# A change to a kernel

A Trainium2 kernel in raw Bass. Each change is traced through the code before it is run; then its result is given, and at the end why.

## The inputs

From the reference program:

~~~python
D_MODEL = 1024
BATCH = 1
SEQ = 512
DEPTH = 1
H_A = 8
DQK_A = D_MODEL // 16
DV_A = D_MODEL // 8
QK_A = H_A * DQK_A
V_A = H_A * DV_A
CHUNK = 64
CONV_K = 4
H_B = 8
HD_B = D_MODEL // 8
W_B = H_B * HD_B
QBLK = 128
D_FF = 4 * D_MODEL
EPS = 1e-6
IN_SIZES = (QK_A, QK_A, V_A, V_A, H_A, H_A, W_B, W_B, W_B, D_MODEL, D_MODEL)
IN_COLS = sum(IN_SIZES)
N_MIXERS = 2
RMS_EPS = 1e-6
GN_EPS = 1e-6
NEG_INF = -1e30
NSA_HEADS = 16
NSA_HEAD_DIM = 64
NSA_KV_GROUPS = 4
NSA_Q_PER_GROUP = NSA_HEADS // NSA_KV_GROUPS
NSA_WIDTH = NSA_HEADS * NSA_HEAD_DIM
NSA_KV_WIDTH = NSA_KV_GROUPS * NSA_HEAD_DIM
CMP_BLOCK = 32
CMP_STRIDE = 16
CMP_HIDDEN = 256
SLC_BLOCK = 64
SLC_TOPN = 16
SLC_Q_BLOCK = 32
WIN_SIZE = 512
WIN_Q_BLOCK = 128
FORCED_SCORE = 1e3
NSA_PROJ = NSA_WIDTH + 6 * NSA_KV_WIDTH + 3 * NSA_HEADS + 3 * NSA_WIDTH
REL_BUCKETS = 32
REL_MAX_DIST = 128
RET_HEADS = 4
RET_QK_DIM = 256
RET_V_DIM = 512
RET_QK_WIDTH = RET_HEADS * RET_QK_DIM
RET_CHUNK = 128
def setup_inputs(seed=0):
    out = dict(first_inputs(seed))
    for name, value in second_inputs(seed + 1).items():
        if name != "x":
            out[name + "_2"] = value
    return out
def setup_inputs(seed=0):
    import zlib
    import numpy as np
    out = dict(_drawn_inputs(seed))
    spreads = {}
    factors = {'b_gate': 8.0, 'sb_q_norm_g': 3.121, 'sb_k_norm_g': 2.911, 'nsa_cmp_k_pos_2': 2.681}
    for name, (base, spread) in spreads.items():
        noise = np.random.default_rng([zlib.crc32(name.encode()), seed]).standard_normal(out[name].shape)
        drawn = base * np.exp(spread * noise) if base else spread * noise
        out[name] = __import__('jax').numpy.asarray(drawn.astype(out[name].dtype))
    for name, factor in factors.items():
        out[name] = (out[name] * factor).astype(out[name].dtype)
    return out
~~~

## The kernel

This version passes the check below. Parts that the changes do not touch are left out, as marked.

~~~python
from contextlib import ExitStack
import numpy as np
import concourse.bass as bass
from concourse import mybir
ALU = mybir.AluOpType
ACT = mybir.ActivationFunctionType
AX_X = mybir.AxisListType.X
F32 = mybir.dt.float32
F32R = mybir.dt.float32r
P = 128
S = 512
D = 1024
TB = S // P
KT = D // P
SLAB = 256
WIDE = 512
HALF_K = KT // 2
# ... lines 18 to 20 left out
EPS = 1e-6
HA = 8
# ... lines 23 to 26 left out
HN = 16
# ... lines 28 to 33 left out
BUCKETS = 32
NEG = -1e30
QA, KA, VA, OA, IF = 0, 512, 1024, 2048, 3072
QB, KB, VB, GA, GB = 3088, 4112, 5136, 6160, 7184
NQ, NKC, NVC, NKS, NVS, NKW, NVW, NG, NZ = 0, 1024, 1280, 1536, 1792, 2048, 2304, 2560, 2608
CAUSAL_AT = (0, 512, 1024, 896)
CAUSAL_W = (512, 384, 256, 128)
# ... lines 41 to 44 left out
V_MIX, V_MLP, V_PRE, V_MNORM, V_CONV, V_BGATE, V_POSK, V_POSV, V_QN, V_KN, V_ROWS = (
    0, 8, 16, 24, 32, 64, 80, 96, 112, 113, 114)
C_ID, C_TRI, C_NEG, C_MIN, C_STRIP, C_VALID, C_ALL = 0, 128, 256, 384, 512, 592, 596
REV = S + P
COPIES = 16
OH_REV, OH_W = 1024, 1024 + REV
VEC_PARTS = (("mix_g", (V_MIX, 8)), ("mlp_g", (V_MLP, 8)), ("pre_g", (V_PRE, 8)),
             ("mnorm_g", (V_MNORM, 8)), ("conv_w", (V_CONV, 32)), ("b_gate", (V_BGATE, 16)),
             ("pos_k", (V_POSK, 16)), ("pos_v", (V_POSV, 16)), ("qn_g", (V_QN, 1)), ("kn_g", (V_KN, 1)))
SYNC_VECS = 5
# ... lines 55 to 74 left out
class Order:
    def __init__(self, eng, sem):
        self.eng, self.sem, self.n, self.shift = eng, sem, 0, 0
    def link(self, ins):
        ins.then_inc(self.sem, 1)
        self.n += 1
        self.eng.wait_ge(self.sem, self.n + self.shift)
def program(nc, a, out):
    with ExitStack() as ctx:
        def sem(name):
            return ctx.enter_context(nc.semaphore(name))
        base = -(-nc.sbuf_base // 64) * 64
        top = [base]
        def sb(name, shape, dt=F32, at=None):
            size = int(np.prod(shape[1:])) * 4
            if at is None:
                at = top[0]
                top[0] += -(-size // 32) * 32
                assert top[0] <= nc.sbuf_usable_end, (name, top[0])
            return nc.alloc_sbuf_tensor_at(name, shape, dt, offset=at)
        x_sb = sb("x_sb", [P, TB, D])
        act_hi = sb("act_hi", [P, KT, S], F32R)
        act_lo = sb("act_lo", [P, KT, S], F32R)
        w_raw = [sb(f"w_raw{i}", [P, KT, SLAB]) for i in range(2)]
        w_hi = [sb(f"w_hi{i}", [P, KT, SLAB], F32R) for i in range(2)]
        w_lo = [sb(f"w_lo{i}", [P, KT, SLAB], F32R) for i in range(2)]
        arena = top[0]
        K16 = 16384
# ... lines 103 to 108 stand in the diff
        q_b = sb("q_b", [P, HB, S], at=arena + 3 * K16)
        k_b = sb("k_b", [P, HB, S], at=arena + 4 * K16)
        v_b = sb("v_b", [P, TB, D], at=arena + K16)
        y_hi = sb("y_hi", [P, KT, S], F32R, at=arena + 3 * K16)
        y_lo = sb("y_lo", [P, KT, S], F32R, at=arena + 4 * K16)
# ... lines 114 to 165 left out
        vec_rows = sb("vec_rows", [V_ROWS, P])
        vec = sb("vec", [P, V_ROWS])
        bif = sb("bif", [32 + HA, 1])
        ones_row = sb("ones_row", [HA, S], at=arena + 3 * K16)
        u_col = sb("u_col", [P, TB, HA])
        ssq = sb("ssq", [P, 4, TB])
        rstd = sb("rstd", [P, 4, TB])
# ... lines 173 to 180 left out
        table = sb("table", [BUCKETS + 1, HN])
# ... lines 182 to 185 left out
        onehot = sb("onehot", [BUCKETS + 1, OH_W], at=t1 + 4096)
        bias_rev_sb = sb("bias_rev_sb", [HN, 640], at=t1 + 4096 + 4 * OH_W)
        bias_fwd_sb = sb("bias_fwd_sb", [P, 8, HN], at=t1 + 4096 + 4 * OH_W + 2560)
# ... lines 189 to 200 left out
        ps_g = ctx.enter_context(nc.psum_tensor("ps_g", [P, 2, 512], F32))
        ps_z = ctx.enter_context(nc.psum_tensor("ps_z", [P, 1536], F32))
        ps_t = ctx.enter_context(nc.psum_tensor("ps_t", [P, 1536], F32))
        ident = cst[:, C_ID:C_ID + P]
        def col(v, k):
            return vec[:, v + k:v + k + 1]
        def row_picker(i, rows_):
# ... lines 208 to 213 stand in the diff
        raw_landed = [sem(f"raw_landed{i}") for i in range(2)]
        hi_done = sem("hi_done")
        lo_done = sem("lo_done")
        tile_ready = sem("tile_ready")
        half_done = sem("half_done")
# ... lines 219 to 224 left out
        vec_t = sem("vec_t")
        vec_ready = sem("vec_ready")
        sq_done = sem("sq_done")
        var_ready = sem("var_ready")
        std_ready = sem("std_ready")
        xn_ready = sem("xn_ready")
        norm_done = sem("norm_done")
        norm_hi = sem("norm_hi")
        norm_lo = sem("norm_lo")
# ... lines 234 to 282 left out
        nsa_in = sem("nsa_in")
        oh_mm = sem("oh_mm")
        oh_cp = sem("oh_cp")
# ... lines 286 to 319 left out
        W, NW = a["w_in"], a["nsa_w_in"]
        slabs = []
        def add(kind, mat, col0, n, row0=0, w=SLAB):
            first = len(slabs)
# ... lines 324 to 338 stand in the diff
        N_GA = add("ga", W, GA, 4)
        N_GB = add("gb", W, GB, 4)
        N_WO = add_wide("wo", a["w_out"], 0, 2)
        N_MLP = len(slabs)
        for quarter in range(4):
            add("up", a["w_up"], quarter * D, 4)
            for p in range(PRODUCTS):
                slabs.append((None, quarter, 0, WIDE, "down", p, None))
        N_NQ = add("nq", NW, NQ, 4)
# ... lines 348 to 357 left out
        N_ZW = add_wide("zw", NW, NZ + 8 * SLAB, 2)
        N_NO = add_wide("no", a["nsa_w_out"], 0, 2)
        N_ALL = len(slabs)
        MLP_SLABS = 4 + PRODUCTS
        SB_CUT = 4
# ... lines 363 to 369 stand in the diff
            return slabs[n][3] // P if slabs[n][4] in FEATURE else TB
        def k_half(n):
            return slabs[n][6]
        def take(kind, bank=None):
            if bank is None:
                bank = (taken[0] + taken[1]) % 2
# ... lines 376 to 400 left out
        tile_of[N_ALL] = len(kinds)
# ... lines 402 to 413 left out
        for kind in kinds:
# ... lines 415 to 427 left out
        def end_tile(n):
            return tile_of[n] + tiles_of(n)
        def bank(t):
            g = bank_of[t]
            return ps_g[:, g, :] if g < 2 else ps_z[:, (g - 2) * 512:(g - 1) * 512]
        def free(t):
            return tile_free[bank_of[t]]
        def wait_tile_free(eng, t):
            eng.wait_ge(free(t), turn_of[t] + 1)
# ... lines 437 to 460 left out
        def slab_view(buf, n):
            if k_half(n) is None and slabs[n][4] != "down":
                return buf[:, :, 0:slabs[n][3]]
            return buf[:].rearrange("p k n -> p (k n)").rearrange("p (k n) -> p k n", n=WIDE)
        def split_hi(act, n):
            if n >= N_ALL:
                return
            b = n % 2
            wait_raw(act, n)
            if n >= 2:
                wait_slab_used(act, n - 2)
            nc.scalar.activation(slab_view(w_hi[b], n), slab_view(raw(n), n), ACT.Copy).then_inc(hi_done, 1)
        def split_lo(dve, n):
            if n >= N_ALL:
                return
            b = n % 2
            dve.wait_ge(hi_done, n + 1)
            nc.vector.tensor_tensor(slab_view(w_lo[b], n), slab_view(raw(n), n),
                                    slab_view(w_hi[b], n).bitcast(F32), ALU.subtract).then_inc(lo_done, 1)
# ... lines 480 to 501 left out
        def mm_half(pe, n, i, first_tile=None, hi=act_hi, lo=act_lo, activation_ready=None):
            t, b, k0 = tile_of[n] + i, n % 2, k_half(n) * HALF_K
            pe.wait_ge(lo_done, n + 1)
            if k_half(n) == 0:
                wait_bank(pe, t)
            m = slice(i * P, (i + 1) * P)
            wh, wl = slab_view(w_hi[b], n), slab_view(w_lo[b], n)
            for k in range(k0, k0 + HALF_K):
                if activation_ready is not None and i == 0:
                    activation_ready(k)
                if first_tile is not None and i == 0:
                    wait_tile_free(pe, first_tile + k)
                for j, (act, w) in enumerate(((hi, wh), (hi, wl), (lo, wh))):
                    mm = nc.tensor.matmul(bank(t), act[:, k, m], w[:, k - k0, :], start=(k == 0 and j == 0),
                                          stop=(k == KT - 1 and j == 2))
            if k_half(n) == 1:
                mm.then_inc(tile_ready, 1)
            elif i == TB - 1:
                mm.then_inc(half_done, 1)
        def mm_slab(pe, n, first_tile=None, hi=act_hi, lo=act_lo, activation_ready=None):
            for i in range(tiles_of(n)):
                if k_half(n) is None:
                    mm_tile(pe, n, i, hi, lo, activation_ready=activation_ready)
                else:
                    mm_half(pe, n, i, first_tile, hi, lo, activation_ready=activation_ready)
# ... lines 527 to 531 left out
        def feature_tiles(pe, n, src, block_ready, between=None, before=None, late=None):
            t0 = norm_tile_of[n]
            def turn(b, ks):
                for k in ks:
                    mm = nc.tensor.transpose(feature_bank(n, k)[:, b * P:(b + 1) * P],
                                             src(b)[:, k * P:(k + 1) * P], ident)
                    if b == TB - 1:
                        mm.then_inc(tile_ready if k < 2 else norm_done, 1)
            for j in range(TB - 1):
                block_ready(j)
                if j == 0 and before is not None:
                    wait_tile_free(pe, tile_of[before])
                    wait_tile_free(pe, tile_of[before] + 1)
                if late is None:
                    turn(j, range(2, KT))
                elif j == 0:
                    turn(j, (2, 3, 5, 6))
                else:
                    if j == 1:
                        turn(j, (2, 3, 5, 6))
                        late()
                        turn(0, (4, 7))
                    turn(j, (4, 7) if j == 1 else range(2, KT))
            if between is not None:
                between()
            for k in (0, 1):
                wait_bank(pe, t0 + k)
                for j in range(TB - 1):
                    turn(j, (k,))
            block_ready(TB - 1)
            turn(TB - 1, range(KT))
# ... lines 563 to 569 stand in the diff
        def tile_done(eng, t):
            eng.wait_ge(tile_ready, t + 1)
        def after_act(eng, t, k):
            eng.wait_ge(ev_act, act_count[t] + k)
        def after_dve(eng, t, k):
            eng.wait_ge(ev_dve, dve_count[t] + k)
        def act_feature_tile(act, n, k, which, gain):
# ... lines 577 to 583 stand in the diff
        def dve_feature_tile(dve, n, k, which, gain):
            t = norm_tile_of[n] + k
# ... lines 586 to 592 stand in the diff
            else:
                ins = nc.vector.scalar_tensor_tensor(act_lo[:, k, :], src, col(gain, k), hi, ALU.mult,
                                                     ALU.subtract)
            ins.then_inc(free(t) if k < 2 else norm_lo, 1)
        def act_evacuate(act, n, i):
            kind, s = slabs[n][4], slabs[n][5]
            t = tile_of[n] + i
# ... lines 600 to 609 left out
            if kind in ("va", "vb"):
                dst = v_a if kind == "va" else v_b
                nc.scalar.copy(dst[:, i, cols], bank(t)[:, 0:slabs[n][3]]).then_inc(done, 1)
            elif kind == "qb":
                dst = q_b[:, f, :] if f < HB else k_b[:, f - HB, :]
                nc.scalar.copy(dst, ps_g[:, g, :]).then_inc(done, 1)
# ... lines 616 to 619 left out
            elif kind == "gb":
# ... lines 621 to 623 left out
                nc.scalar.copy(y_hi[:, f, :], ev_t[:, g, :]).then_inc(ev_act, 1)
# ... lines 625 to 652 left out
            elif kind == "no":
                after_act(act, t, -1)
                nc.scalar.activation(ev_t[:, g, :], bank(t), ACT.Square,
                                     accum_out=ssq_y[:, i, s:s + 1]).then_inc(ev_act, 1)
# ... lines 657 to 665 left out
        def dve_evacuate(dve, order, n, i):
# ... lines 667 to 672 left out
            if kind == "conv":
# ... lines 674 to 678 left out
                for back in (1, 2, 3):
                    w = col(V_CONV, 8 * (3 - back) + f)
                    ins = nc.vector.scalar_tensor_tensor(y[:, back:S], ps[:, 0:S - back], w,
# ... lines 682 to 715 left out
            elif kind == "nz":
# ... lines 717 to 720 left out
                if branch == 0:
                    nc.vector.tensor_tensor(o_a[:, i, c], o_a[:, i, c], e, ALU.mult).then_inc(done, 1)
# ... lines 723 to 740 left out
        def dve_slab(dve, order, n):
# ... lines 742 to 746 left out
            for i in range(tiles_of(n)):
                dve_evacuate(dve, order, n, i)
                if i == 0 and token_major:
                    split_lo(dve, n + 1)
        def act_slab(act, n):
            split_hi(act, n + 1)
# ... lines 753 to 759 stand in the diff
            for p, (j0, j1) in enumerate(NORM_PARTS[which], parts_before(which)):
                for j in range(j0, j1):
                    block_there(j)
                    ins = nc.scalar.activation(xn[j][:], x_sb[:, j, :], ACT.Square,
                                               accum_out=ssq[:, which, j:j + 1])
                ins.then_inc(sq_done, 1)
                act.wait_ge(var_ready, p + 1)
                nc.scalar.activation(rstd[:, which, j0:j1], ssq[:, which, j0:j1],
                                     ACT.Sqrt).then_inc(std_ready, 1)
        def dve_rms(dve, order, which):
            parts, first = NORM_PARTS[which], parts_before(which)
            def mean_square(p):
                if p < len(parts):
                    dve.wait_ge(sq_done, first + p + 1)
                    v = ssq[:, which, parts[p][0]:parts[p][1]]
                    nc.vector.tensor_scalar(v, v, 1.0 / D, EPS, ALU.mult, ALU.add).then_inc(var_ready, 1)
            mean_square(0)
            for p, (j0, j1) in enumerate(parts):
                dve.wait_ge(std_ready, first + p + 1)
                r = rstd[:, which, j0:j1]
                order.link(nc.vector.reciprocal(r, r))
                for j in range(j0, j1):
                    nc.vector.tensor_scalar(xn[j][:], x_sb[:, j, :], rstd[:, which, j:j + 1], None,
# ... lines 783 to 788 stand in the diff
            return prod_count(q, p, i)
        def down_operand(p):
            if p == M6:
                return mix2_parts
            j = 0 if p in (M1, M5, M3) else 1
            half = slice(0, HALF_S) if p in (M1, M2, M3, M7) else slice(HALF_S, S)
# ... lines 795 to 809 left out
        def _(sp):
            def load_slab(n):
                mat, row0, col0, w, _, _, kh = slabs[n]
                b = raw_of[n]
                if raw_before[n] is not None:
                    sp.wait_ge(lo_done, raw_before[n] + 1)
                if kh is not None:
                    src = mat[row0:row0 + HALF_K * P, col0:col0 + w].rearrange("(k p) n -> p k n", p=P)
                    sp.dma_start(slab_view(w_raw[b], n), src).then_inc(raw_landed[b], 16)
                    return
                parts = ((0, 0, 32), (32, HA, w - 32)) if n == N_IF else ((0, 0, w),)
                for at, skip, m in parts:
                    src = mat[row0:row0 + D, col0 + skip:col0 + skip + m]
# ... lines 823 to 835 stand in the diff
                if q == 0:
                    sp.wait_ge(tile_ready, tile_of[N_MLP] - 2)
                else:
                    last_split = {0: M6, 1: M4, 2: M5, 3: M3}[i]
                    sp.wait_ge(lo_done, N_MLP + MLP_SLABS * (q - 1) + 4 + last_split + 1)
                    if i == 0:
                        sp.wait_ge(mixed_w, 4 * q)
                src = down_rows[:, q, i % 2, :, WIDE * (i // 2):WIDE * (i // 2 + 1)]
                sp.dma_start(down_raw[i][:], src).then_inc(down_in[i], 16)
# ... lines 845 to 860 left out
            for n in range(N_NQ, N_ALL):
                if n == N_KC:
                    wait_tile_free(sp, tile_of[N_NQ] - 1)
# ... lines 864 to 869 left out
                if n == N_NO:
                    sp.wait_ge(s_pv, 32)
                    sp.dma_start(gain_bc[:], a["post_gain"].partition_broadcast(P)).then_inc(gain_in, 16)
                load_slab(n)
            out_rows = out.rearrange("(b p) n -> p b n", p=P)
            for b in range(TB):
                sp.wait_ge(out_ready, b + 1)
                sp.dma_start(out_rows[:, b, :], xo[:, b, :]).then_inc(out_done, 16)
            sp.wait_ge(out_done, 16 * TB)
        @block.tensor
        def _(pe):
# ... lines 881 to 914 stand in the diff
                return nc.tensor.matmul(ps_t[at:at + HB, 1024:1536], row_picker(f // 2, HB), ev_t[:, f % 2, :],
                                        start=(f < 2), stop=(f >= 14), skip_group_check=True)
            for h in range(HA):
# ... lines 918 to 925 stand in the diff
                for b in range(TB):
                    at, w = CAUSAL_AT[b], CAUSAL_W[b]
                    for j, q in enumerate((a_q_hi, a_q_lo)):
                        mm = nc.tensor.matmul(ps_z[:, at:at + w], a_keys[:, b * P:(b + 1) * P],
                                              q[:, b * P:S], start=(j == 0), stop=(j == 1))
                mm.then_inc(a_scores, 1)
# ... lines 932 to 939 stand in the diff
                    at, w = CAUSAL_AT[b], CAUSAL_W[b]
                    mm = nc.tensor.matmul(ps_t[:, 512 + b * P:1024], v_a[:, b, h * P:(h + 1) * P],
                                          decay[:, at:at + w], start=(b == 0), stop=(b == TB - 1))
                nc.tensor.matmul(ps_t[0:HA, 1024:1024 + P], row_picker(h, HA), decay[:, 0:P],
# ... lines 944 to 961 left out
            def sb_values(h):
# ... lines 963 to 965 left out
                if h == 0:
                    wait_tile_free(pe, end_tile(N_VB + 3) - 2)
                    wait_tile_free(pe, end_tile(N_VB + 3) - 1)
# ... lines 969 to 1017 left out
            def down_product(q, p):
# ... lines 1019 to 1022 left out
                wh, wl = slab_view(w_hi[n % 2], n), slab_view(w_lo[n % 2], n)
# ... lines 1024 to 1221 left out
            for i in (1, 2, 3):
                mm_half(pe, N_ZW, i)
            for n in range(N_ZW + 1, N_NO):
                mm_slab(pe, n)
            feature_tiles(pe, N_NO, lambda b: o_a[:, b, :],
                          lambda b: wait_tile_free(pe, tile_of[N_NO - 1] + b), before=N_NO - 1)
            for n in range(N_NO, N_NO + 4):
                mm_slab(pe, n, activation_ready=features_ready(pe, n, 3) if n == N_NO else None)
# ... lines 1230 to 1241 stand in the diff
                    act.wait_ge(ev_act, act_count[end_tile(N_QA + 3)])
                else:
                    act.wait_ge(a_scores, h)
                nc.scalar.copy(a_keys[half:half + 64, :], qk_a[half:half + 64, 4 + ft, :])
# ... lines 1246 to 1266 stand in the diff
                if f >= 2:
                    act.wait_ge(a_ssq, f // 2 + f % 2)
                src = q_b[:, f, :] if f < HB else k_b[:, f - HB, :]
                wait_tile_free(act, tile_of[N_QB] + f)
                nc.scalar.activation(ev_t[:, f % 2, :], src, ACT.Square).then_inc(b_sq, 1)
            for h in range(HA):
                n = N_QB + h
# ... lines 1274 to 1292 left out
                nc.scalar.activation(num_sq[:], ps_t[:, 512:1024], ACT.Square).then_inc(a_num, 1)
# ... lines 1294 to 1296 left out
            nc.scalar.activation(rows[2][:], ps_t[0:HA, 1024:1536], ACT.Abs).then_inc(den_abs, 1)
# ... lines 1298 to 1418 left out
            def exps(u):
                act.wait_ge(s_max, u + 1)
                for b in range(TB):
                    p = probs[u % 2][:, ROWS_AT[b]:ROWS_AT[b] + ROWS_W[b]]
                    ins = nc.scalar.activation(p, p, ACT.Exp, bias=rneg[:, u % 2, b:b + 1],
                                               accum_out=rsum[:, u % 2, b:b + 1])
# ... lines 1425 to 1452 left out
            for u in range(32):
# ... lines 1454 to 1456 left out
                nc.scalar.copy(probs_t[:, 0:512], ps_t[:, 0:512]).then_inc(s_ta, 1)
# ... lines 1458 to 1475 left out
            for n in range(N_NO, N_ALL):
                split_hi(act, n + 1)
                for i in range(0 if k_half(n) == 0 else tiles_of(n)):
                    act_evacuate(act, n, i)
                    if n == N_ALL - 1:
                        act.wait_ge(var_ready, parts_before(3) + i + 1)
                        r = rstd[:, 3, i:i + 1]
                        nc.scalar.activation(r, r, ACT.Sqrt).then_inc(std_ready, 1)
# ... lines 1484 to 1502 stand in the diff
                dve.wait_ge(a_qk_hi, h + 1)
                nc.vector.tensor_tensor(a_keys[other, :], qk_a[own, 4 + ft, :],
                                        a_keys[own, :].bitcast(F32), ALU.subtract)
                for to in (own, other):
# ... lines 1507 to 1522 stand in the diff
                    order.link(nc.vector.tensor_tensor(rows[1][:], rows[1][:], rows[0][:], ALU.subtract))
                    order.link(nc.vector.tensor_tensor_scan(rows[2][:], ones_row[:], rows[1][:], 0.0,
                                                            ALU.mult, ALU.add))
                    nc.vector.tensor_tensor(rows[3][:], rows[3][:], rows[2][:], ALU.subtract)\
                        .then_inc(u_ready, 1)
                    dve.wait_ge(u_ready, 1)
                    order.link(nc.vector.tensor_tensor_scan(rows[0][:], rows[3][:], rows[3][:], 0.0,
# ... lines 1530 to 1538 stand in the diff
            for h in range(HA):
                split_lo(dve, N_QB + h + 1)
                dve.wait_ge(a_scores, h + 1)
                dve.wait_ge(a_masked, h + 1)
                nc.vector.scalar_tensor_tensor(decay[:], ps_z[:, 0:CAUSAL], DQK ** -0.5, decay[:], ALU.mult,
                                               ALU.mult).then_inc(a_probs, 1)
                if h < HA - 1:
                    a_lo(h + 1)
            def normalize(h):
                for e, (t, gain) in enumerate(((q_b, gq_s[:]), (k_b, col(V_KN, 0)))):
                    i = bc_load(h, e)
                    dve.wait_ge(bc_in[i % 8], 16 * (i // 8 + 1))
                    nc.vector.scalar_tensor_tensor(t[:, h, :], t[:, h, :], gain, bc[i % 8][:], ALU.mult,
                                                   ALU.mult).then_inc(b_normed, 1)
# ... lines 1553 to 1561 left out
            nc.vector.scalar_tensor_tensor(stats[32:32 + HA, :], ps_t[32:32 + HA, 1024:1536], 1.0 / P,
                                           den_sq[32:32 + HA, :], ALU.mult, ALU.add).then_inc(stat_sums, 1)
            dve.wait_ge(stat_roots, 1)
            nc.vector.reciprocal(stats[:], stats[:]).then_inc(stats_done, 1)
# ... lines 1566 to 1569 left out
            for h in range(HB):
# ... lines 1571 to 1582 left out
                for b in range(TB):
                    zd = ps_z[:, CAUSAL_AT[b]:CAUSAL_AT[b] + P]
                    ins = nc.vector.tensor_tensor(zd, zd, cst[:, C_MIN:C_MIN + P], ALU.min)
# ... lines 1586 to 1701 left out
            def cmp_logits(b):
# ... lines 1703 to 1708 left out
                for gg in range(2):
                    at = 512 * (b % 2) + 4 * gg * 2 * CPAD
                    ins = nc.vector.tensor_tensor(
# ... lines 1712 to 1748 left out
            for b in range(TB):
# ... lines 1750 to 1757 left out
                for e, ps in enumerate(cmp_outputs(b)):
                    ins = nc.vector.tensor_tensor(
# ... lines 1760 to 1763 left out
            for u in range(32):
# ... lines 1765 to 1779 left out
                for c, back in ((0, 1), (1, -1)):
# ... lines 1781 to 1785 left out
                    ins = nc.vector.tensor_tensor(
# ... lines 1787 to 1797 left out
            for b in range(TB):
# ... lines 1799 to 1801 left out
                nc.vector.tensor_scalar(r, r, 1.0 / D, EPS, ALU.mult, ALU.add).then_inc(var_ready, 1)
                dve.wait_ge(std_ready, parts_before(3) + b + 1)
                order.link(nc.vector.reciprocal(r, r))
                wait_tile_free(dve, tile_of[N_ALL - 1] + b)
                nc.vector.scalar_tensor_tensor(xo[:, b, :], y2[:, b, :], r, x_sb[:, b, :],
                                               ALU.mult, ALU.add).then_inc(out_ready, 1)
        @block.gpsimd
        def _(pool):
# ... lines 1810 to 1816 left out
            for name, (r0, k) in VEC_PARTS[SYNC_VECS:]:
                pool.dma_start(vec_rows[r0:r0 + k, :], a[name]).then_inc(vec_in_pool, 16)
            for c in range(2):
                pool.dma_start(bif[32 * c:32 * c + HA, :], a["b_if"][HA * c:HA * (c + 1), :])\
# ... lines 1821 to 1826 stand in the diff
            pool.dma_start(a["bias_fwd"].rearrange("(c p) h -> p c h", p=P), bias_fwd_sb[:])\
                .then_inc(bias_out, 16)
            def load_m(h):
                pool.dma_start(m_bc[h % 2][:], a["m_rows"][h].partition_broadcast(P)).then_inc(m_in[h % 2], 16)
            pool.wait_ge(const_in, 16)
# ... lines 1832 to 1839 left out
            for h in range(HA):
# ... lines 1841 to 1847 left out
                s0, s1, s2, s3 = (decay[:, CAUSAL_AT[b]:CAUSAL_AT[b] + CAUSAL_W[b]] for b in range(TB))
# ... lines 1849 to 1913 left out
            def key_lo(c):
# ... lines 1915 to 1917 left out
                for to in (0, 64):
                    ins = nc.gpsimd.tensor_tensor(k_lo[c % 2][to:to + 64, :], keys[half:half + 64, g // 2, :],
# ... lines 1920 to 1937 left out
DRAM = dict(
# ... lines 1939 to 1942 left out
    mix_g=("norm_mix_g", (8, P)), mlp_g=("norm_mlp_g", (8, P)), pre_g=("pre_norm_gain_2", (8, P)),
# ... lines 1944 to 1948 left out
def build(nc, inputs):
# ... lines 1950 to 1957 left out
    table = np.asarray(inputs["rel_bias_table_2"])
# ... lines 1959 to 1973 left out
~~~

## The check

Each version is built for the chip and then run in the instruction-level simulator with its race detector on. The run must end, and the outputs must be finite and agree with the reference within bounds. A version can fail by a data race, a semaphore race, a deadlock, NaN or inf, wrong values, a read of memory that it has not written, or a refusal by the build. The simulator fills memory that was never written with NaN and refuses most reads of bytes that still belong to an earlier tile.

## Change 1, to the kernel above

~~~diff
--- before.py
+++ after.py
@@ -103,6 +103,7 @@
         top[0] += 6 * K16
         xn = [sb(f"xn{b}", [P, D], at=arena + 2 * K16 + 4096 * b if b < 3
                  else arena + 5 * K16) for b in range(TB)]
+        gain_row = sb("gain_row", [1, D], at=arena + 4 * K16)
         qk_a = sb("qk_a", [P, 8, S], at=arena)
         v_a = sb("v_a", [P, TB, D], at=arena + K16)
         y_f = sb("y_f", [P, 8, S], at=arena + 2 * K16)
@@ -208,6 +209,15 @@
             at = C_STRIP + 39 - i
             return cst[:, at:at + rows_]
         const_in = sem("const_in")
+        gain_row_in = sem("gain_row_in")
+        ones_set = sem("ones_set")
+        gain_spread = sem("gain_spread")
+        first_w_in = sem("first_w_in")
+        first_w_hi = sem("first_w_hi")
+        first_w_lo = sem("first_w_lo")
+        first_t = sem("first_t")
+        first_hi = sem("first_hi")
+        first_lo = sem("first_lo")
         x_in = [sem(f"x_in{b}") for b in range(TB)]
         vec_in = sem("vec_in")
         vec_in_pool = sem("vec_in_pool")
@@ -324,15 +334,16 @@
             for i in range(n):
                 slabs.append((mat, row0, col0 + i * w, w, kind, i, None))
             return first
-        def add_wide(kind, mat, col0, n, row0=0):
+        def add_wide(kind, mat, col0, n, row0=0, s0=0):
             first = len(slabs)
-            for i in range(n):
+            for i in range(s0, s0 + n):
                 for half in range(2):
                     slabs.append((mat, row0 + half * HALF_K * P, col0 + i * WIDE, WIDE, kind, i, half))
             return first
+        N_VA = add_wide("va", W, VA, 1)
+        N_IF = add("if", W, IF, 1, w=P)
         N_QA = add("conv", W, QA, 4)
-        N_IF = add("if", W, IF, 1, w=P)
-        N_VA = add_wide("va", W, VA, 2)
+        N_VA2 = add_wide("va", W, VA, 1, s0=1)
         N_QB = add("qb", W, QB, 8)
         N_VB = add_wide("vb", W, VB, 2)
         N_OA = add("oa", W, OA, 4)
@@ -363,7 +374,7 @@
         FEATURE = {"conv", "if", "ng", "qb", "oa", "ga", "gb", "up", "nq", "nkc", "nvc", "nks", "nkw"}
         BY_ACT = {"norm": 1, "conv": 1, "no": 1, "oa": 1, "ga": 1, "gb": 2, "up": 3, "nz": 1, "zw": 1}
         BY_DVE = {"gb": 1}
-        norm_before = {N_QA, N_MLP, N_NQ, N_NO}
+        norm_before = {N_MLP, N_NQ, N_NO}
         tile_of, norm_tile_of, half_of, kinds = {}, {}, {}, []
         bank_of, turn_of, taken = [], [], [0] * 4
         def tiles_of(n):
@@ -563,7 +574,7 @@
         def features_ready(pe, n, which):
             def wait(k):
                 if k >= 2:
-                    pe.wait_ge(norm_lo, 6 * which + k - 1)
+                    pe.wait_ge(norm_lo, 6 * (which - 1) + k - 1)
                 elif k == 1:
                     wait_tile_free(pe, norm_tile_of[n] + 1)
             return wait
@@ -577,7 +588,7 @@
             if k < 2:
                 tile_done(act, norm_tile_of[n] + k)
             else:
-                act.wait_ge(norm_done, 6 * which + k - 1)
+                act.wait_ge(norm_done, 6 * (which - 1) + k - 1)
             scale = 1.0 if gain is None else col(gain, k)
             nc.scalar.activation(act_hi[:, k, :], feature_bank(n, k), ACT.Copy,
                                  scale=scale).then_inc(ev_act if k < 2 else norm_hi, 1)
@@ -586,7 +597,7 @@
             if k < 2:
                 after_act(dve, t, 1)
             else:
-                dve.wait_ge(norm_hi, 6 * which + k - 1)
+                dve.wait_ge(norm_hi, 6 * (which - 1) + k - 1)
             src, hi = feature_bank(n, k), act_hi[:, k, :].bitcast(F32)
             if gain is None:
                 ins = nc.vector.tensor_tensor(act_lo[:, k, :], src, hi, ALU.subtract)
@@ -753,7 +764,7 @@
             if k_half(n) != 0:
                 for i in range(tiles_of(n)):
                     act_evacuate(act, n, i)
-        NORM_PARTS = (((0, 1), (1, 3), (3, 4)), ((0, 3), (3, 4)), ((0, 3), (3, 4)))
+        NORM_PARTS = (((0, 1), (1, 2), (2, 3), (3, 4)), ((0, 3), (3, 4)), ((0, 3), (3, 4)))
         def parts_before(which):
             return sum(len(parts) for parts in NORM_PARTS[:which])
         def act_rms(act, which, block_there):
@@ -783,6 +794,13 @@
                                             ALU.mult).then_inc(xn_ready, 1)
                     if j == (j0 if which else j1 - 1):
                         mean_square(p + 1)
+        FIRST_BANKS = ((ps_z[:, 1024:1536], ps_t[:, 0:512]), (ps_t[:, 512:1024], ps_t[:, 1024:1536]))
+        def first_bank(b, j):
+            return FIRST_BANKS[j][b % 2]
+        def first_blocks(t, b, j):
+            return t[:, 4 * j:4 * j + 4, b * P:(b + 1) * P]
+        def first_pieces(buf, e):
+            return slab_view(buf, N_VA)[:, 2 * e:2 * e + 2, :]
         def prod_count(q, p, i):
             return 2 * (PRODUCTS * q + p) + i + 1
         def added(q, p, i):
@@ -823,13 +841,17 @@
                     sp.dma_start(w_raw[b][:, :, at:at + m], src.rearrange("(k p) n -> p k n", p=P))\
                         .then_inc(raw_landed[b], 16)
             x_rows = a["x"].rearrange("(b p) n -> p b n", p=P)
-            for b in range(TB):
+            sp.dma_start(x_sb[:, 0, :], x_rows[:, 0, :]).then_inc(x_in[0], 16)
+            first_rows = W[0:HALF_K * P, VA:VA + WIDE].rearrange("(k p) n -> p k n", p=P)
+            sp.dma_start(first_pieces(w_raw[0], 0), first_rows[:, 0:2, :]).then_inc(first_w_in, 16)
+            sp.dma_start(first_pieces(w_raw[0], 1), first_rows[:, 2:4, :]).then_inc(raw_landed[0], 16)
+            for b in range(1, TB):
                 sp.dma_start(x_sb[:, b, :], x_rows[:, b, :]).then_inc(x_in[b], 16)
-            for name, (r0, k) in VEC_PARTS[:SYNC_VECS]:
-                sp.dma_start(vec_rows[r0:r0 + k, :], a[name]).then_inc(vec_in, 16)
-            for n in range(N_MLP):
-                if n == 1:
-                    sp.wait_ge(raw_landed[0], 16)
+            for n in range(1, N_MLP):
+                if n == 2:
+                    sp.wait_ge(first_w_lo, 1)
+                    for name, (r0, k) in VEC_PARTS[:SYNC_VECS]:
+                        sp.dma_start(vec_rows[r0:r0 + k, :], a[name]).then_inc(vec_in, 16)
                 load_slab(n)
             down_rows = a["w_down"].rearrange("(q h k p) n -> p q h k n", h=2, k=HALF_K, p=P)
             def load_down(q, i):
@@ -881,34 +903,70 @@
             def turn_vectors():
                 pe.wait_ge(vec_in, 16 * SYNC_VECS)
                 pe.wait_ge(vec_in_pool, 16 * (len(VEC_PARTS) - SYNC_VECS + 2))
-                nc.tensor.transpose(ps_g[:, 0, 0:V_ROWS], vec_rows[:], ident[0:V_ROWS, 0:V_ROWS])\
+                nc.tensor.transpose(ps_z[:, 1024:1024 + V_ROWS], vec_rows[:], ident[0:V_ROWS, 0:V_ROWS])\
                     .then_inc(vec_t, 1)
-                pe.wait_ge(vec_ready, 1)
-            feature_tiles(pe, N_QA, lambda b: xn[b], lambda b: pe.wait_ge(xn_ready, b + 1), turn_vectors)
+            def bias_rows():
+                pe.wait_ge(nsa_in, 32)
+                nc.tensor.matmul(ps_t[0:HN, 512:1024], table[:], onehot[:, OH_REV:OH_REV + 512],
+                                 start=True, stop=True)
+                nc.tensor.matmul(ps_t[0:HN, 1024:1152], table[:],
+                                 onehot[:, OH_REV + 512:OH_REV + 640], start=True, stop=True)
+                for c in range(8):
+                    mm = nc.tensor.matmul(ps_t[:, 1152 + HN * c:1152 + HN * (c + 1)],
+                                          onehot[:, c * P:(c + 1) * P], table[:], start=True,
+                                          stop=True)
+                mm.then_inc(oh_mm, 1)
+            def first_turns(b):
+                pe.wait_ge(xn_ready, b + 1)
+                for j in range(2):
+                    if b >= 2:
+                        pe.wait_ge(first_lo, 2 * (b - 2) + j + 1)
+                    for k in range(4):
+                        mm = nc.tensor.transpose(first_bank(b, j)[:, k * P:(k + 1) * P],
+                                                 xn[b][:, (4 * j + k) * P:(4 * j + k + 1) * P], ident)
+                    mm.then_inc(first_t, 1)
+            pe.wait_ge(gain_row_in, 16)
+            pe.wait_ge(ones_set, 1)
+            for c in range(2):
+                mm = nc.tensor.matmul(ps_g[:, c, :], ones_row[0:1, 0:P], gain_row[:, c * 512:(c + 1) * 512],
+                                      start=True, stop=True)
+            mm.then_inc(gain_spread, 1)
+            pe.wait_ge(const_in, 16)
+            first_turns(0)
+            pe.wait_ge(first_w_lo, 1)
+            wh, wl = slab_view(w_hi[0], N_VA), slab_view(w_lo[0], N_VA)
+            for b in range(TB):
+                t, m = tile_of[N_VA] + b, slice(b * P, (b + 1) * P)
+                if b == 2:
+                    pe.wait_ge(xn_ready, TB)
+                pe.wait_ge(first_hi, 2 * b + 1)
+                for k in range(HALF_K):
+                    if k == 2:
+                        pe.wait_ge(lo_done, 1)
+                    nc.tensor.matmul(bank(t), act_hi[:, k, m], wh[:, k, :], start=(k == 0), stop=False)
+                    nc.tensor.matmul(bank(t), act_hi[:, k, m], wl[:, k, :], start=False, stop=False)
+                    if k == 0:
+                        pe.wait_ge(first_lo, 2 * b + 1)
+                    mm = nc.tensor.matmul(bank(t), act_lo[:, k, m], wh[:, k, :], start=False, stop=False)
+                    if k == 2 and b < TB - 1:
+                        first_turns(b + 1)
+            mm.then_inc(half_done, 1)
+            for b in range(TB):
+                pe.wait_ge(first_lo, 2 * b + 2)
+                mm_half(pe, N_VA + 1, b)
+            turn_vectors()
+            bias_rows()
+            mm_slab(pe, N_IF)
             for n in range(N_QA, N_QA + 4):
-                mm_slab(pe, n, activation_ready=features_ready(pe, n, 0) if n == N_QA else None)
-                if n == N_QA:
-                    pe.wait_ge(nsa_in, 32)
-                    nc.tensor.matmul(ps_t[0:HN, 512:1024], table[:], onehot[:, OH_REV:OH_REV + 512],
-                                     start=True, stop=True)
-                    nc.tensor.matmul(ps_t[0:HN, 1024:1152], table[:],
-                                     onehot[:, OH_REV + 512:OH_REV + 640], start=True, stop=True)
-                    for c in range(8):
-                        mm = nc.tensor.matmul(ps_t[:, 1152 + HN * c:1152 + HN * (c + 1)],
-                                              onehot[:, c * P:(c + 1) * P], table[:], start=True,
-                                              stop=True)
-                    mm.then_inc(oh_mm, 1)
-            mm_slab(pe, N_IF)
-            mm_slab(pe, N_VA)
-            mm_slab(pe, N_VA + 1)
-            mm_slab(pe, N_VA + 2)
+                mm_slab(pe, n)
+            mm_slab(pe, N_VA2)
             pe.wait_ge(u_ready, 1)
             pe.wait_ge(oh_cp, 2)
             for b in range(TB):
                 mm = nc.tensor.transpose(ps_t[:, 1024 + b * HA:1024 + (b + 1) * HA],
                                          rows[3][:, b * P:(b + 1) * P], ident[0:HA, 0:HA])
             mm.then_inc(u_t, 1)
-            mm_slab(pe, N_VA + 3)
+            mm_slab(pe, N_VA2 + 1)
             def row_square(pe, f):
                 pe.wait_ge(b_sq, f + 1)
                 at = 64 + 32 * (f % 2)
@@ -918,8 +976,8 @@
                 n = N_QB + h
                 if h == 0:
                     pe.wait_ge(u_col_ready, 1)
-                    wait_tile_free(pe, tile_of[N_VA + 3])
-                    wait_tile_free(pe, tile_of[N_VA + 3] + 1)
+                    wait_tile_free(pe, tile_of[N_VA2 + 1])
+                    wait_tile_free(pe, tile_of[N_VA2 + 1] + 1)
                 else:
                     pe.wait_ge(a_probs, h)
                 pe.wait_ge(a_qk, h + 1)
@@ -932,8 +990,8 @@
                 mm_tile(pe, n, 0)
                 pe.wait_ge(a_probs, h + 1)
                 if h == 0:
-                    wait_tile_free(pe, end_tile(N_VA + 3) - 2)
-                    wait_tile_free(pe, end_tile(N_VA + 3) - 1)
+                    wait_tile_free(pe, end_tile(N_VA2 + 1) - 2)
+                    wait_tile_free(pe, end_tile(N_VA2 + 1) - 1)
                 else:
                     pe.wait_ge(a_num, h)
                 for b in range(TB):
@@ -1230,12 +1288,43 @@
         @block.scalar
         def _(act):
             order = Order(act, act_order)
+            act.dma_start(gain_row[:], a["mix_g"].rearrange("(o a) b -> o (a b)", o=1)).then_inc(gain_row_in, 16)
             act.dma_start(cst[:], a["cst"]).then_inc(const_in, 16)
-            act_rms(act, 0, lambda b: act.wait_ge(x_in[b], 16))
-            split_hi(act, 0)
+            act.wait_ge(ones_set, 1)
+            order.link(nc.scalar.activation(ssq[0:1, 0, 0:1], ones_row[0:1, 0:1], ACT.Sqrt))
+            def first_squares(b):
+                act.wait_ge(x_in[b], 16)
+                nc.scalar.activation(xn[b][:], x_sb[:, b, :], ACT.Square,
+                                     accum_out=ssq[:, 0, b:b + 1]).then_inc(sq_done, 1)
+            def first_root(b):
+                act.wait_ge(var_ready, b + 1)
+                nc.scalar.activation(rstd[:, 0, b:b + 1], ssq[:, 0, b:b + 1], ACT.Sqrt).then_inc(std_ready, 1)
+            def first_high(b, j):
+                act.wait_ge(first_t, 2 * b + j + 1)
+                nc.scalar.copy(first_blocks(act_hi, b, j), first_bank(b, j).rearrange("p (k t) -> p k t", t=P))\
+                    .then_inc(first_hi, 1)
+            first_squares(0)
+            first_root(0)
+            act.wait_ge(first_w_in, 16)
+            nc.scalar.copy(first_pieces(w_hi[0], 0), first_pieces(w_raw[0], 0)).then_inc(first_w_hi, 1)
+            act.wait_ge(raw_landed[0], 16)
+            nc.scalar.copy(first_pieces(w_hi[0], 1), first_pieces(w_raw[0], 1)).then_inc(hi_done, 1)
+            first_high(0, 0)
+            first_squares(1)
+            first_root(1)
+            first_high(0, 1)
+            first_squares(2)
+            first_root(2)
+            first_high(1, 0)
+            first_squares(3)
+            first_root(3)
+            first_high(1, 1)
+            first_high(2, 0)
+            split_hi(act, 1)
+            first_high(2, 1)
+            first_high(3, 0)
+            first_high(3, 1)
             act.wait_ge(vec_ready, 1)
-            for k in range(KT):
-                act_feature_tile(act, N_QA, k, 0, V_MIX)
             def a_hi(h):
                 half, ft = 64 * (h % 2), h // 2
                 if h == 0:
@@ -1246,21 +1335,21 @@
                 for to in (0, 64):
                     ins = nc.scalar.copy(a_q_hi[to:to + 64, :], qk_a[half:half + 64, ft, :])
                 ins.then_inc(a_qk_hi, 1)
-            for n in range(N_QA, N_QB):
-                if n != N_IF:
+            for n in range(N_VA, N_QB):
+                if n not in (N_VA, N_IF):
                     split_hi(act, n + 1)
-                if n == N_VA:
+                if n == N_QA:
                     wait_tile_free(act, tile_of[N_IF])
                     order.link(nc.scalar.activation(rows[0][:], rows[2][:], ACT.Abs))
                     order.link(nc.scalar.activation(rows[0][:], rows[0][:], ACT.Exp, scale=-1.0))
                     nc.scalar.activation(rows[0][:], rows[0][:], ACT.Ln, bias=1.0).then_inc(gate_act, 1)
                 for i in range(0 if k_half(n) == 0 else tiles_of(n)):
-                    if n == N_IF - 1 and i == 1:
+                    if n == N_IF - 1 and i == TB - 1:
                         split_hi(act, N_IF + 1)
                     act_evacuate(act, n, i)
-                if n == N_VA + 1:
+                if n == N_VA2:
                     a_hi(0)
-                if n == N_VA + 2:
+                if n == N_QA + 1:
                     act.wait_ge(gate_dve, 1)
                     nc.scalar.activation(rows[1][:], rows[1][:], ACT.Exp, scale=-1.0).then_inc(gate_act, 1)
             def square(f):
@@ -1484,19 +1573,56 @@
         @block.vector
         def _(dve):
             order = Order(dve, dve_order)
-            order.link(nc.vector.memset(ones_row[:], 1.0))
-            dve.wait_ge(const_in, 16)
-            dve_rms(dve, order, 0)
+            nc.vector.memset(ones_row[:], 1.0).then_inc(ones_set, 1)
+            def first_mean(b):
+                dve.wait_ge(sq_done, b + 1)
+                v = ssq[:, 0, b:b + 1]
+                nc.vector.tensor_scalar(v, v, 1.0 / D, EPS, ALU.mult, ALU.add).then_inc(var_ready, 1)
+            def first_normed(b):
+                dve.wait_ge(std_ready, b + 1)
+                r = rstd[:, 0, b:b + 1]
+                order.link(nc.vector.reciprocal(r, r))
+                if b == 0:
+                    dve.wait_ge(gain_spread, 1)
+                nc.vector.scalar_tensor_tensor(xn[b][:], x_sb[:, b, :], r, ps_g[:].rearrange("p a n -> p (a n)"),
+                                               ALU.mult, ALU.mult).then_inc(xn_ready, 1)
+            def first_low(b, j):
+                dve.wait_ge(first_hi, 2 * b + j + 1)
+                nc.vector.tensor_tensor(first_blocks(act_lo, b, j),
+                                        first_bank(b, j).rearrange("p (k t) -> p k t", t=P),
+                                        first_blocks(act_hi, b, j).bitcast(F32), ALU.subtract).then_inc(first_lo, 1)
+            first_mean(0)
+            first_normed(0)
+            dve.wait_ge(first_w_hi, 1)
+            nc.vector.tensor_tensor(first_pieces(w_lo[0], 0), first_pieces(w_raw[0], 0),
+                                    first_pieces(w_hi[0], 0).bitcast(F32), ALU.subtract).then_inc(first_w_lo, 1)
+            first_low(0, 0)
+            first_mean(1)
+            first_normed(1)
+            first_low(0, 1)
+            first_mean(2)
+            first_low(1, 0)
+            first_normed(2)
+            first_mean(3)
+            first_low(1, 1)
+            first_normed(3)
+            first_low(2, 0)
+            first_low(2, 1)
+            first_low(3, 0)
+            dve.wait_ge(lo_done, 1)
+            split_lo(dve, 1)
+            first_low(3, 1)
             dve.wait_ge(vec_t, 1)
-            nc.vector.tensor_copy(vec[:], ps_g[:, 0, 0:V_ROWS]).then_inc(vec_ready, 1)
+            nc.vector.tensor_copy(vec[:], ps_z[:, 1024:1024 + V_ROWS]).then_inc(vec_ready, 1)
             dve.wait_ge(vec_ready, 1)
             order.link(nc.vector.tensor_scalar(gq_s[:], col(V_QN, 0), HD ** -0.5, None, ALU.mult))
             order.link(nc.vector.memset(k_diag[:], 0.0))
             nc.vector.tensor_scalar(mn_q[:], vec[:, V_MNORM:V_MNORM + HA], 0.25, None, ALU.mult)
             order.link(nc.vector.tensor_scalar(half_bg[:], vec[:, V_BGATE:V_BGATE + HA], 0.5, None, ALU.mult))
-            split_lo(dve, 0)
-            for k in range(KT):
-                dve_feature_tile(dve, N_QA, k, 0, V_MIX)
+            dve.wait_ge(oh_mm, 1)
+            nc.vector.tensor_copy(bias_rev_sb[:], ps_t[0:HN, 512:1152]).then_inc(oh_cp, 1)
+            nc.vector.tensor_copy(bias_fwd_sb[:], ps_t[:, 1152:1152 + 8 * HN]
+                                  .rearrange("p (c h) -> p c h", h=HN)).then_inc(oh_cp, 1)
             def a_lo(h):
                 half, ft = 64 * (h % 2), h // 2
                 own, other = slice(half, half + 64), slice(64 - half, 128 - half)
@@ -1507,16 +1633,11 @@
                     ins = nc.vector.tensor_tensor(a_q_lo[to, :], qk_a[own, ft, :],
                                                   a_q_hi[own, :].bitcast(F32), ALU.subtract)
                 ins.then_inc(a_qk, 1)
-            for n in range(N_QA, N_QB):
+            for n in range(N_VA + 1, N_QB):
                 split_lo(dve, n + 1)
                 for i in range(0 if k_half(n) == 0 else tiles_of(n)):
                     dve_evacuate(dve, order, n, i)
                 if n == N_QA:
-                    dve.wait_ge(oh_mm, 1)
-                    nc.vector.tensor_copy(bias_rev_sb[:], ps_t[0:HN, 512:1152]).then_inc(oh_cp, 1)
-                    nc.vector.tensor_copy(bias_fwd_sb[:], ps_t[:, 1152:1152 + 8 * HN]
-                                          .rearrange("p (c h) -> p c h", h=HN)).then_inc(oh_cp, 1)
-                if n == N_VA:
                     wait_tile_free(dve, tile_of[N_IF])
                     dve.wait_ge(gate_act, 1)
                     order.link(nc.vector.tensor_scalar(rows[1][:], rows[2][:], 0.0, None, ALU.min))
@@ -1530,9 +1651,8 @@
                                                             ALU.max, ALU.max))
                     nc.vector.tensor_tensor(rows[1][:], rows[2][:], rows[0][:], ALU.add).then_inc(gate_dve, 1)
                     nc.vector.tensor_scalar(rows[0][:], rows[0][:], -1.0, None, ALU.mult).then_inc(gate_dve, 1)
-                if n == N_VA + 1:
+                if n == N_VA2:
                     a_lo(0)
-                if n == N_VA + 2:
                     dve.wait_ge(u_t, 1)
                     nc.vector.tensor_copy(u_col[:], ps_t[:, 1024:1024 + TB * HA]
                                           .rearrange("p (b h) -> p b h", h=HA)).then_inc(u_col_ready, 1)
@@ -1821,6 +1941,9 @@
                     .then_inc(vec_in_pool, 16)
             pool.dma_start(table[:], a["table"]).then_inc(nsa_in, 16)
             pool.dma_start(onehot[:], a["onehot"]).then_inc(nsa_in, 16)
+            pool.wait_ge(hi_done, 1)
+            nc.gpsimd.tensor_tensor(first_pieces(w_lo[0], 1), first_pieces(w_raw[0], 1),
+                                    first_pieces(w_hi[0], 1).bitcast(F32), ALU.subtract).then_inc(lo_done, 1)
             pool.wait_ge(oh_cp, 2)
             pool.dma_start(a["bias_rev"], bias_rev_sb[:].unsqueeze(1).broadcast_to([HN, COPIES, REV]))\
                 .then_inc(bias_out, 16)
~~~

### Trace

1. Hunks in order.
- `gain_row` [1, 1024] is placed at arena+4*K16.
- Nine semaphores are added.
- `add_wide` gains `s0`. Slabs become VA 0,1; IF 2; QA 3..6; VA2 7,8; QB from 9.
- `norm_before` loses N_QA, and the feature counts use `which - 1`.
- NORM_PARTS[0] gets four parts.
- `first_bank`, `first_blocks` and `first_pieces` are added.
- SP issues x block 0, two pieces of slab 0, x 1..3, slab 1, then the vectors at n == 2.
- PE spreads the gain into `ps_g`, interleaves transposes with slab 0, then runs slab 1, vectors, bias rows, IF, QA and VA2.
- ACT and DVE get hand-scheduled first norms; gate and copy steps move.
- Pool makes the low part of piece 1 of slab 0.

2. Who writes the new gain operand? ACT issues the `gain_row` DMA, and PE waits `gain_row_in` 16 and `ones_set` 1. Both matmuls have K=1, M=128, N=512, one bank each. DVE waits `gain_spread` before its first read. `scalar_tensor_tensor` has x in SBUF and only `ps_g` in PSUM, which fits the one-PSUM-tensor limit in the Trainium skill's PSUM page. `gain_row` overlaps `k_b`, written by QB much later, while `ones_row` (arena+3*K16), `xn[0..2]` (arena+2*K16) and `xn[3]` (arena+5*K16) are apart from it. The space is inside the arena.

3. Does slab 0 overwrite the gain while DVE still reads `ps_g`? The code waits `xn_ready` TB only at b == 2, so tiles 0 and 1 must be in `ps_z`. The assignment is left out. The printed evidence is the h == 0 step: before scores write `ps_z`, PE waits for the first two tiles of the last VA slab, and only after `mm_tile` for the last two, needed for `v_a`. That matches tiles 0,1 in `ps_z` banks 0,1 and tiles 2,3 in `ps_g`. With that order, b=2 starts after all four normed blocks.

4. Transpose banks. b=0: `ps_z` 1024 and `ps_t` 512. b=1: `ps_t` 0 and `ps_t` 1024. b=2 and b=3 reuse them. PE waits `first_lo` 1,2 for b=2 and 3,4 for b=3. Each low waits for its high, so both readers are finished. ACT reads before DVE in each bank, and PE is elsewhere: no bank collision.

5. Deadlock by hand.
- ACT: squares 0, root 0, pieces, high(0,0), squares 1, root 1, high(0,1), squares 2, root 2, high(1,0), squares 3, root 3, high(1,1), high(2,0), split 1, then the rest.
- DVE: mean 0, normed 0, piece 0 low, low(0,0), mean 1, normed 1, low(0,1), mean 2, low(1,0), normed 2, mean 3, low(1,1), normed 3.
- Root 3 needs mean 3, which needs low(1,0), which needs high(1,0), issued before root 3.
- high(1,0) needs turns(1), made by PE at b=0, k=2 after `xn_ready` 2 and `lo_done` 1.
- At b=1, k=2 PE needs `xn_ready` 3, available after low(1,0). At b=2 it needs 4, after low(1,1), whose transposes exist.
- turns(3) needs `first_lo` 4.
- b=3 needs `first_hi` 7, behind split_hi(1), which needs only slab 1's load. Every wait is reachable.

6. Operand readiness. Both `first_hi` and `first_lo` rise in order (b,j), so counts 2b+1 mean (b,0) and 2b+2 mean (b,1). Slab 0 at k=0,1 uses piece 0, covered by `first_w_lo`. At k=2 `lo_done` 1 covers Pool's piece, and `hi_done` 1 behind it covers ACT's. k=4..7 use slab 1 after `first_lo` 2b+2 and `lo_done` 2. `start` is true once per bank, and the last matmul raises `half_done` once.

7. Could the shared `lo_done` be a semaphore race? Pool makes 1. DVE waits for 1 before split_lo(1) makes 2, so the producers are ordered. Only ACT raises `hi_done`. Pool's subtraction touches SBUF only, so no PSUM operand bars it from that engine. SP refills `w_raw[0]` for slab 2 after `first_w_lo` and, by `raw_before`, `lo_done` 1.

8. Removed waits. DVE no longer waits `const_in`, but PE does before the transposes, and `first_hi` carries that order to DVE. PE no longer waits `vec_ready` after `turn_vectors`. It writes `ps_z` 1024 after `first_lo` 8, and the next writer of that bank is the scores, after `a_qk`, later on DVE than the vector copy. The memset of `ones_row` reaches DVE's scan through `gain_spread`. Bias rows write `ps_t` 512..1280 after `first_lo` 8; u transposes wait `oh_cp` 2.

9. Slab loops. ACT at n=1 runs split_hi(2), evacuates tiles 0..2, then split_hi(3) needs slab 1's use, already finished on PE independently. DVE at n=1 runs split_lo(2), and at n=2 split_lo(3) needs `hi_done` 4, met. At n=3 ACT splits 4 and sends `gate_act`. DVE runs the gate after evacuation, and `gate_dve` is awaited by ACT at n=4. At n=7 DVE splits slab 8 and makes a_lo(0) before waiting `u_t`. PE reaches `u_t` after slab 7 and `u_ready`, both available. a_hi(0) waits for conv evacuation through slab 6, past by then.

10. Indices and counts. VA2 has i=1: source VA+512 and `s` = 1, destination columns 512..1023. `sq_done`, `var_ready` and `std_ready` get four increments in norm 0, equal to `parts_before(1)`=4. Feature counts for MLP, NQ and NO start at 0, 6 and 12, matching six increments each without norm 0. `xn_ready` stays at four. The gain is applied once, in `xn`, and the V_MIX feature scaling is gone.

11. Where do `rows` live? The IF tile now lands before conv. The placement of `rows` and conv's scratch is left out, so an alias cannot be decided; no printed line shows one.

12. The forecast is a pass. The riskiest access is slab 0's write into `ps_g` under DVE's gain reads, closed by `pe.wait_ge(xn_ready, TB)` with tiles 2,3 in `ps_g`. The remainder is left-out bank assignment and aliasing.

Verdict before the run: it passes the check (chance of passing: 80 in 100).

### Result

The version passed the check. It also gave the right result on a Trainium2 chip.

## Why change 1 passed

A near version failed with a data race:

~~~text
PsumBankConflict: PSUM bank conflict (core 0): DVE READ(ps_t) and the earlier PE WRITE(ps_t) both use PSUM bank 7, partitions 0-31, and nothing orders them: the earlier instruction is PE instruction #133 and engine DVE is only synchronized with PE instructions through #131.
Prior Instruction I-575 :  PE Matmult out=[dt.float32@ps_t_set+1024:[[1536, 16], [1, 128]]] in=[dt.float32@onehot_166_set+1536:[[1664, 33], [1, 128]], dt.float32@table_161_set:[[16, 33], [1, 16]]] start_tensor_calc=True stop_tensor_calc=True tile_size=(64, 32) tile_position=(0, 0) 
[cut]
~~~

From that version to this one:

~~~diff
--- before.py
+++ after.py
@@ -904,5 +904,5 @@
                 pe.wait_ge(vec_in, 16 * SYNC_VECS)
                 pe.wait_ge(vec_in_pool, 16 * (len(VEC_PARTS) - SYNC_VECS + 2))
-                nc.tensor.transpose(ps_t[:, 1280:1280 + V_ROWS], vec_rows[:], ident[0:V_ROWS, 0:V_ROWS])\
+                nc.tensor.transpose(ps_z[:, 1024:1024 + V_ROWS], vec_rows[:], ident[0:V_ROWS, 0:V_ROWS])\
                     .then_inc(vec_t, 1)
             def bias_rows():
@@ -1614,5 +1614,5 @@
             first_low(3, 1)
             dve.wait_ge(vec_t, 1)
-            nc.vector.tensor_copy(vec[:], ps_t[:, 1280:1280 + V_ROWS]).then_inc(vec_ready, 1)
+            nc.vector.tensor_copy(vec[:], ps_z[:, 1024:1024 + V_ROWS]).then_inc(vec_ready, 1)
             dve.wait_ge(vec_ready, 1)
             order.link(nc.vector.tensor_scalar(gq_s[:], col(V_QN, 0), HD ** -0.5, None, ALU.mult))
~~~

The easiest break was the removal of `pe.wait_ge(vec_ready, 1)` after `turn_vectors`. PE now runs straight into `bias_rows` while DVE may still be copying the vectors.

In the near version the vectors lay at `ps_t[:, 1280:1280 + V_ROWS]`. `bias_rows` writes `ps_t[0:HN, 1024:1152]` and then columns 1152 to 1279. All of these lie in the third 512-column bank of `ps_t`, the message's bank 7.

The message puts PE #133, the matmul to `ps_t+1024`, against a DVE read ordered only through PE #131. The DVE instruction is not named. The repair moves only the transpose and the `vec` copy and it passes, so the read is the `vec` copy; #131 is then likely the transpose that raises `vec_t`. Disjoint columns do not help: the Trainium skill's PSUM page says that two engines collide per bank and 32-partition quadrant, so a chip run of the near version could be harmed (not run).

Here the transpose and copy use `ps_z[:, 1024:1024 + V_ROWS]`, a bank that `bias_rows` never touches. PE's earlier wait for `first_lo` 8 frees it of feature reads. The printed `bank(t)` with four `taken` entries reaches only `ps_z` columns 0 to 1023. The first scores write comes after `pe.wait_ge(u_col_ready, 1)` and `a_qk`, both raised by DVE after the copy.

The trace in hindsight. Step 8 decided it: it noticed the lost `vec_ready` wait, placed the vectors in `ps_z` 1024 and the bias rows in `ps_t` 512 to 1280, and followed the `ps_z` bank to its next writer, the scores. Step 12 ranked the gain reads in `ps_g` as riskiest, though the near version broke at the vector copy.

Step 3 inferred the tile order from the waits at `h == 0`, because the bank assignment is left out. Step 10's destination columns and step 11's `rows` aliasing also rest on left-out lines. The pass settles those doubts for this version, and the correct chip run agrees.

To carry over. When a change drops the wait between a PE write that DVE copies out and PE's following matmuls, check that none of those matmuls writes the copied bank and quadrant, even at disjoint columns, and follow that bank to its next writer.
